# A change to a kernel

A Trainium2 kernel in Tile. Each change is traced through the code before it is run; then its result is given, and at the end why.

## The inputs

From the reference program:

~~~python
D_MODEL = 2048
BATCH = 1
SEQ = 256
DEPTH = 1
ALPHA = (2.0 * DEPTH) ** 0.25
BETA = (8.0 * DEPTH) ** -0.25
LN_EPS = 1e-5
RMS_EPS = 1e-5
SSD_D_INNER = 2 * D_MODEL
SSD_HEAD_DIM = 64
SSD_N_HEADS = SSD_D_INNER // SSD_HEAD_DIM
SSD_N_GROUPS = 8
SSD_HEADS_PER_GROUP = SSD_N_HEADS // SSD_N_GROUPS
SSD_D_STATE = 128
SSD_CONV_W = 4
SSD_CONV_DIM = SSD_D_INNER + 2 * SSD_N_GROUPS * SSD_D_STATE
SSD_CHUNK = 128
GLA_N_HEADS = 4
GLA_D_KEY = D_MODEL // 2
GLA_D_VALUE = D_MODEL
GLA_HEAD_K = GLA_D_KEY // GLA_N_HEADS
GLA_HEAD_V = GLA_D_VALUE // GLA_N_HEADS
GLA_GATE_RANK = 16
GLA_GATE_NORMALIZER = 16.0
GLA_CHUNK = 64
D_FF = 4 * D_MODEL
IN_SPLIT_SIZES = (SSD_D_INNER, SSD_CONV_DIM, SSD_N_HEADS, GLA_D_KEY, GLA_D_KEY, GLA_D_VALUE, GLA_D_VALUE, GLA_GATE_RANK, D_MODEL, D_MODEL)
D_IN_PROJ = SSD_D_INNER + SSD_CONV_DIM + SSD_N_HEADS + 2 * GLA_D_KEY + 2 * GLA_D_VALUE + GLA_GATE_RANK + 2 * D_MODEL
kernel_name = 'hybrid_ssd_gla_deepnorm'
~~~

The reference program's inputs, by name, type and shape:

~~~text
x: float32 [1, 256, 2048]
w_in: float32 [1, 2048, 20560]
ssd_conv_w: float32 [1, 4, 6144]
ssd_conv_b: float32 [1, 6144]
ssd_dt_bias: float32 [1, 64]
ssd_A_log: float32 [1, 64]
ssd_D: float32 [1, 64]
ssd_norm_w: float32 [1, 4096]
gla_gk_w: float32 [1, 16, 1024]
gla_gk_b: float32 [1, 1024]
gla_norm_w: float32 [1, 512]
w_ssd_branch: float32 [1, 4096, 2048]
w_gla_branch: float32 [1, 2048, 2048]
gate_bias: float32 [1, 2, 2048]
w_out: float32 [1, 2048, 2048]
ln1_g: float32 [1, 2048]
ln1_b: float32 [1, 2048]
w_up: float32 [1, 2048, 8192]
w_down: float32 [1, 8192, 2048]
ln2_g: float32 [1, 2048]
ln2_b: float32 [1, 2048]
~~~

## The kernel

This version passes the check below.

~~~python
from collections import deque
from contextlib import ExitStack
import numpy as np
import concourse.bass as bass
import concourse.tile as tile
from concourse import mybir
from concourse.masks import make_identity
from concourse._compat import with_exitstack
F32 = mybir.dt.float32
F32R = mybir.dt.float32r
AF = mybir.ActivationFunctionType
ALU = mybir.AluOpType
PSUM = bass.MemoryType.PSUM
DRAM = bass.MemoryType.DRAM
P = 128
T = 256
D = 2048
KT = D // P
ALPHA = 2.0 ** 0.25
EPS = 1e-5
NG = 8
NH = 4
NF_G = 6
NF_S = 7
C_Z, C_XS, C_B, C_C, C_DT = 0, 4096, 8192, 9216, 10240
C_Q, C_K, C_V, C_G, C_LR = 10304, 11328, 12352, 14400, 16448
C_GS, C_GG = 16464, 18512
K_CW, K_CB, K_SN, K_GN, K_GKB, K_GB, K_L1G, K_L1B, K_DTB, K_AL, K_END = (
    0, 192, 240, 272, 276, 284, 316, 332, 348, 349, 350)
def weight_plan():
    plan = []
    for h in range(NH):
        if h == 0:
            for i in range(4):
                plan += [("A", "w_in", 512 * i, c) for c in (C_V, C_G)]
                if i == 1:
                    plan.append(("S", "w_in", 0, 0))
        else:
            for c in (C_V, C_G):
                plan += [("A", "w_in", 512 * i, c + h * 512) for i in range(4)]
        for c in (C_Q, C_K):
            plan += [("B", "w_in", 0, c + h * 256 + i * P) for i in range(2)]
    plan += [("B", "w_in", 0, C_GG + f * P) for f in range(NF_G)]
    for f in range(KT):
        plan.append(("B", "w_gla_branch", 0, f * P))
        if f + NF_G < KT:
            plan.append(("B", "w_in", 0, C_GG + (f + NF_G) * P))
    for g in range(NG):
        plan += [("B", "w_in", 0, C_XS + g * 512 + i * P) for i in range(4)]
        plan += [("B", "w_in", 0, C_B + g * P), ("B", "w_in", 0, C_C + g * P)]
        plan += [("A", "w_in", 512 * i, C_Z + g * 512) for i in range(4)]
    plan += [("B", "w_in", 0, C_GS + f * P) for f in range(NF_S)]
    for f in range(KT):
        plan += [("B", "w_ssd_branch", r, f * P) for r in (0, 2048)]
        if f + NF_S < KT:
            plan.append(("B", "w_in", 0, C_GS + (f + NF_S) * P))
    for n in range(4):
        plan += [("R" if n == 3 else "A", "w_out", 512 * i, n * 512) for i in range(4)]
    def up(g):
        head = [("R", "w_up", 512 * i, 0) for i in range(4)] if g == 0 else []
        return head + [("B", "w_up", 0, g * 2048 + f * P) for f in range(len(head), 16)]
    def down(g):
        return [("R" if g == 3 and n == 3 else "A", "w_down", g * 2048 + 512 * i, n * 512)
                for n in range(4) for i in range(4)]
    plan += up(0) + up(1) + down(0) + up(2) + down(1) + up(3) + down(2) + down(3)
    return plan
class Stream:
    def __init__(self, tc, ctx, ws, plan):
        self.nc = tc.nc
        self.ws = ws
        self.plan = plan
        self.raw_pool = ctx.enter_context(tc.tile_pool(name="wraw", bufs=3))
        self.spl_pool = ctx.enter_context(tc.tile_pool(name="wspl", bufs=3))
        self.raws = deque()
        self.resident = None
        self.before = {}
        self.n_raw = 0
        self.halves = deque()
        self.n_half = 0
        self.pos = 0
    def _load(self):
        if self.n_raw < len(self.plan):
            if self.n_raw in self.before:
                self.before[self.n_raw]()
            t = self.raw_pool.tile([P, 2048], F32, name="wr", tag="wr")
            self.nc.sync.dma_start(t, self.ws[self.n_raw])
            self.raws.append(t)
            self.n_raw += 1
    def start(self, between):
        t = self.raw_pool.tile([P, 2048], F32, name="wr", tag="wr")
        for i in range(4):
            q = slice(i * 512, (i + 1) * 512)
            self.nc.sync.dma_start(t[:, q], self.ws[0, :, q])
            between(i)
        self.raws.append(t)
        self.n_raw = 1
        self._load()
        self._load()
    def split_first(self, i):
        if i % 2 == 0:
            hi = self.spl_pool.tile([P, 1024], F32R, name="whi", tag="whi")
            lo = self.spl_pool.tile([P, 1024], F32R, name="wlo", tag="wlo")
            self.halves.append((hi, lo))
            self.n_half += 1
        hi, lo = self.halves[-1]
        q = slice(i % 2 * 512, i % 2 * 512 + 512)
        raw = self.raws[0][:, i * 512:(i + 1) * 512]
        self._two(hi[:, q], lo[:, q], raw)
        if i == 3:
            self.raws.popleft()
    def _two(self, hi, lo, raw):
        self.nc.scalar.copy(hi, raw)
        self.nc.vector.tensor_tensor(lo, raw, hi.bitcast(F32), ALU.subtract)
    def _split(self):
        u, s = divmod(self.n_half, 2)
        while self.n_raw <= u + 2 and self.n_raw < len(self.plan):
            self._load()
        raw = self.raws[0][:, s * 1024:(s + 1) * 1024]
        if self.plan[u][0] == "R":
            hi, lo = self.resident(self.plan[u][1], self.plan[u][2] // 256 % 8 + s)
        else:
            hi = self.spl_pool.tile([P, 1024], F32R, name="whi", tag="whi")
            lo = self.spl_pool.tile([P, 1024], F32R, name="wlo", tag="wlo")
        self._two(hi, lo, raw)
        self.halves.append((hi, lo))
        self.n_half += 1
        if s == 1:
            self.raws.popleft()
    def ahead(self, n):
        while len(self.halves) < n and self.n_half < 2 * len(self.plan):
            self._split()
    def half(self):
        self.ahead(3)
        return self.halves.popleft()
    def expect(self, form, mat, row, col):
        assert self.plan[self.pos] == (form, mat, row, col), (self.plan[self.pos], form, mat, row, col)
        self.pos += 1
@with_exitstack
def hybrid_layer(ctx, tc, ws, xT, x, cst, gkw, dpar, lnp, out):
    nc = tc.nc
    V, S, G, PE = nc.vector, nc.scalar, nc.gpsimd, nc.tensor
    cp = ctx.enter_context(tc.tile_pool(name="const", bufs=1))
    big = ctx.enter_context(tc.tile_pool(name="big", bufs=1))
    psm = ctx.enter_context(tc.tile_pool(name="psm", bufs=4, space=PSUM))
    pss = ctx.enter_context(tc.tile_pool(name="pss", bufs=4, space=PSUM))
    bsum = ctx.enter_context(tc.tile_pool(name="bsum", bufs=3))
    dr = ctx.enter_context(tc.tile_pool(name="dr", bufs=1, space=DRAM))
    st = Stream(tc, ctx, ws, weight_plan())
    def mtile():
        return psm.tile([P, 512], F32, name="mm", tag="mm")
    def stile():
        return pss.tile([P, 512], F32, name="sd", tag="sd")
    warm = cp.tile([P, P], F32, name="warm")
    V.memset(warm, 1.0)
    warm_act = cp.tile([P, 1], F32, name="warm_act")
    S.copy(warm_act, warm[:, 0:1])
    ps0 = stile()
    for _ in range(10):
        PE.matmul(ps0[:, 0:P], warm, warm, start=True, stop=True)
    ident = cp.tile([P, P], F32, name="ident")
    make_identity(nc, ident)
    tril = cp.tile([P, P], F32, name="tril")
    G.memset(tril, 1.0)
    G.affine_select(out=tril, in_=tril, pattern=[[1, P]], compare_op=ALU.is_ge,
                    fill=0.0, base=0, channel_multiplier=-1)
    nhalf = cp.tile([P, 1], F32, name="nhalf")
    G.memset(nhalf, -0.5)
    one = cp.tile([P, 1], F32, name="one")
    G.memset(one, 1.0)
    mask64 = cp.tile([P, 4, 64], F32, name="mask64")
    G.memset(mask64, 1.0)
    G.memset(mask64[:, :, 0:1], 0.0)
    mask128 = cp.tile([64, 2, 128], F32, name="mask128")
    G.memset(mask128, 1.0)
    G.memset(mask128[:, :, 0:1], 0.0)
    def kcol(i, rows=P):
        return K[0:rows, i:i + 1]
    side = deque()
    def run_side(n):
        while n > 0 and side:
            try:
                if next(side[0]) == "blocked":
                    return
                n -= 1
            except StopIteration:
                side.popleft()
    def drain(gen=None):
        while side and (gen is None or gen in side):
            run_side(1)
    STEPS = 2
    def mm_b(form, mat, col, acts, steps=STEPS, bank=None):
        ps = (bank or mtile)()
        n = len(acts)
        for r, act in enumerate(acts):
            st.expect(form, mat, r * 2048, col)
            for s in range(2):
                hi, lo = st.half()
                hi = hi.rearrange("p (k c) -> p k c", k=8)
                lo = lo.rearrange("p (k c) -> p k c", k=8)
                for k in range(8):
                    kt = s * 8 + k
                    a = act(kt)
                    first = r == 0 and kt == 0
                    last = r == n - 1 and kt == 15
                    PE.matmul(ps, hi[:, k], a.rearrange("p s t -> p (s t)"), start=first, stop=False)
                    PE.matmul(ps[:, T:], lo[:, k], a[:, 0], start=False, stop=last)
                run_side(steps)
        y = bsum.tile([P, T], F32, name="bsum", tag="bsum")
        S.copy(y, ps[:, T:])
        V.tensor_tensor(y, ps[:, 0:T], y, ALU.add)
        return y
    def a_unit(ps, mat, row, col, u, act, steps=STEPS):
        st.expect("A", mat, row + u * 512, col)
        for s in range(2):
            hi, lo = st.half()
            hi = hi.rearrange("p (k c) -> p k c", k=2)
            lo = lo.rearrange("p (k c) -> p k c", k=2)
            for k in range(2):
                kt = u * 4 + s * 2 + k
                a = act(kt)
                ah, al = a[:, 0], a[:, 1]
                for t in range(2):
                    tt = slice(t * P, (t + 1) * P)
                    PE.matmul(ps[t], ah[:, tt], hi[:, k], start=kt == 0, stop=False)
                    PE.matmul(ps[t], ah[:, tt], lo[:, k], start=False, stop=False)
                    PE.matmul(ps[t], al[:, tt], hi[:, k], start=False, stop=kt == 15)
            run_side(steps)
    def mm_a(mat, row, col, act, steps=STEPS):
        ps = [mtile(), mtile()]
        for u in range(4):
            a_unit(ps, mat, row, col, u, act, steps)
        return ps
    def mm_r(mat, row, col, act, after, steps=STEPS):
        kept = []
        for t in range(2):
            ps = mtile()
            tt = slice(t * P, (t + 1) * P)
            for i in range(8):
                if t == 0:
                    if i % 2 == 0:
                        st.expect("R", mat, row + i * 256, col)
                    kept.append(st.half())
                hi, lo = (a.rearrange("p (k c) -> p k c", k=2) for a in kept[i])
                for k in range(2):
                    kt = 2 * i + k
                    a = act(kt)
                    ah, al = a[:, 0], a[:, 1]
                    PE.matmul(ps, ah[:, tt], hi[:, k], start=kt == 0, stop=False)
                    PE.matmul(ps, ah[:, tt], lo[:, k], start=False, stop=False)
                    PE.matmul(ps, al[:, tt], hi[:, k], start=False, stop=kt == 15)
                if t == 1:
                    st.ahead(min(i, 4))
                run_side(steps)
            after(t, ps)
    def rstd_of(pool, ss, scale):
        v = pool.tile([P, 1], F32, name="rv", tag="rv", bufs=2)
        r = pool.tile([P, 1], F32, name="rr", tag="rr", bufs=2)
        V.tensor_scalar(v, ss, scale, EPS, ALU.mult, ALU.add)
        G.tensor_tensor(r, v, nhalf, ALU.pow)
        return r
    xs = big.tile([P, KT, 2, T], F32R, name="act", tag="act")
    def xact(kt):
        return xs[:, kt]
    K = cp.tile([P, K_END], F32, name="K")
    Dbc = cp.tile([P, 64], F32, name="Dbc")
    ysplit = ctx.enter_context(tc.tile_pool(name="ysplit", bufs=8))
    def ypair():
        return ysplit.tile([P, 4, 2, T], F32R, name="ys", tag="ys")
    def resident(mat, i):
        if mat == "w_down" and i >= 4:
            if i == 4:
                last.append(big.tile([P, KT, 2, T], F32R, name="act", tag="act"))
            a = last[0][:, 4 * (i - 4):4 * (i - 3)]
        else:
            a = ypair()
        a = a.rearrange("p k s t -> p (k s t)")
        return a[:, 0:1024], a[:, 1024:2048]
    last = []
    st.resident = resident
    def yact(tiles):
        def f(kt):
            return tiles[kt // 4][:, kt % 4]
        return f
    acs_dram = dr.tile([64, T], F32, name="acs_dram")
    mg_dram = [dr.tile([P, T], F32, name=f"mg_dram{f}") for f in range(KT)]
    tokp = cp.tile([P, 6, 64], F32, name="tokp")
    def side_dt(dtT, pool):
        y = dtT
        e = pool.tile([64, T], F32, name="dt_e")
        r = pool.tile([64, T], F32, name="dt_r")
        s2 = pool.tile([64, T], F32, name="dt_s2")
        p = pool.tile([64, T], F32, name="dt_p")
        nA = pool.tile([64, 1], F32, name="dt_nA")
        S.activation(e, y, AF.Abs)
        S.activation(e, e, AF.Exp, scale=-1.0)
        S.activation(nA, kcol(K_AL, 64), AF.Exp)
        V.tensor_scalar(r, e, 2.0, None, ALU.add)
        yield
        V.reciprocal(r, r)
        yield
        V.tensor_tensor(r, r, e, ALU.mult)
        yield
        V.tensor_tensor(s2, r, r, ALU.mult)
        V.tensor_scalar(p, s2, 1.0 / 17.0, None, ALU.mult)
        yield
        for k in range(7, 0, -1):
            V.scalar_tensor_tensor(p, p, 1.0 / (2 * k + 1), s2, ALU.add, ALU.mult)
            yield
        V.scalar_tensor_tensor(p, p, 1.0, r, ALU.add, ALU.mult)
        yield
        V.tensor_scalar(y, y, 0.0, None, ALU.max)
        yield
        V.scalar_tensor_tensor(y, p, 2.0, y, ALU.mult, ALU.add)
        yield
        V.tensor_scalar(p, y, nA, -1.0, ALU.mult, ALU.mult)
        yield
        V.tensor_tensor_scan(e, mask128.rearrange("p c i -> p (c i)"), p, 0.0, ALU.mult, ALU.add)
        nc.scalar.dma_start(acs_dram, e)
        yield
        S.activation(s2[:, 0:P], e[:, 0:P], AF.Exp, scale=-1.0, bias=e[:, P - 1:P])
        S.activation(s2[:, P:T], e[:, P:T], AF.Exp)
        V.tensor_tensor(s2[:, 0:P], s2[:, 0:P], y[:, 0:P], ALU.mult)
        yield
        ps = stile()
        for i, src in enumerate((y[:, 0:P], y[:, P:T], e[:, 0:P], e[:, P:T], s2[:, 0:P], s2[:, P:T])):
            PE.transpose(ps[:, i * 64:(i + 1) * 64], src, ident[0:64, 0:64])
        S.copy(tokp, ps[:, 0:384].rearrange("p (a b) -> p a b", a=6))
        yield
    with tc.tile_pool(name="gla", bufs=1) as gp:
        ga_scope = ExitStack()
        ga = ga_scope.enter_context(tc.tile_pool(name="gla_in", bufs=1, side="right"))
        gkw_sb = ga.tile([16, 1024], F32, name="gkw_sb")
        lrT = ga.tile([16, T], F32, name="lrT")
        dtT = ga.tile([64, T], F32, name="dtT")
        Gs = gp.tile([P, 8, T], F32, name="Gs")
        att = gp.tile([P, 3, P], F32, name="att")
        xp_scope = ExitStack()
        xp = xp_scope.enter_context(tc.tile_pool(name="xin", bufs=1, side="right"))
        xr = {}
        def load_x(*parts):
            for i in parts:
                xr[i] = xp.tile([P, 2, T], F32, name="xr", tag="xr", bufs=4)
                nc.sync.dma_start(xr[i], xT[:, 2 * i:2 * i + 2])
        def split_x(i):
            d = xs[:, 2 * i:2 * i + 2]
            S.copy(d[:, :, 0], xr[i])
            V.tensor_tensor(d[:, :, 1], xr[i], d[:, :, 0].bitcast(F32), ALU.subtract)
        def side_x():
            for i in range(2, 8):
                split_x(i)
                if i < 6:
                    load_x(i + 2)
                yield
        load_x(0)
        st.before[2] = lambda: load_x(2, 3)
        st.start(lambda i: load_x(1) if i == 1 else None)
        split_x(0)
        st.split_first(0)
        st.split_first(1)
        split_x(1)
        st.split_first(2)
        st.split_first(3)
        nc.scalar.dma_start(K, cst)
        nc.scalar.dma_start(Dbc, dpar.broadcast_to([P, 64]))
        nc.scalar.dma_start(gkw_sb, gkw)
        side.append(side_x())
        decayed = []
        def side_gk(dec):
            yb = ga.tile([P, 8, T], F32, name="yb")
            for f2 in range(4):
                ps = stile()
                for j in range(2):
                    f = f2 * 2 + j
                    PE.matmul(ps[:, j * T:(j + 1) * T], gkw_sb[:, f * P:(f + 1) * P], lrT, start=True, stop=True)
                    S.activation(yb[:, f], ps[:, j * T:(j + 1) * T], AF.Identity, bias=kcol(K_GKB + f))
                yield
            for f in range(0, 8, 2):
                S.activation(Gs[:, f:f + 2], yb[:, f:f + 2], AF.Abs)
                S.activation(Gs[:, f:f + 2], Gs[:, f:f + 2], AF.Exp, scale=-1.0)
                yield
            for f in range(0, 8, 2):
                S.activation(Gs[:, f:f + 2], Gs[:, f:f + 2], AF.Ln, bias=one)
                yield
            for f in range(0, 8, 2):
                V.scalar_tensor_tensor(yb[:, f:f + 2], yb[:, f:f + 2], 0.0, Gs[:, f:f + 2], ALU.min, ALU.subtract)
                for j in range(f, f + 2):
                    V.tensor_tensor_scan(Gs[:, j], mask64.rearrange("p c i -> p (c i)"), yb[:, j],
                                         0.0, ALU.mult, ALU.add)
                    yield
                if f == 0:
                    yield from side_decay(0, *dec)
                    decayed.append(1)
        def side_gla(qg, kg, kd, vt, sg, eG, ot):
            for t in range(2):
                tt = slice(t * P, (t + 1) * P)
                ps = stile()
                for kt in range(2):
                    PE.matmul(ps[:, 0:P], kg[:, kt, tt], qg[:, kt, tt], start=kt == 0, stop=kt == 1)
                for kt in range(2):
                    PE.matmul(ps[0:64, P:P + 64], kd[:, kt, t * P:t * P + 64], qg[:, kt, t * P + 64:(t + 1) * P],
                              start=kt == 0, stop=kt == 1)
                S.copy(att[:, t], ps[:, 0:P])
                S.copy(att[0:64, t, 64:P], ps[0:64, P:P + 64])
                G.affine_select(out=att[:, t], in_=att[:, t], pattern=[[1, P]],
                                compare_op=ALU.is_ge, fill=0.0, base=0, channel_multiplier=-1)
                yield
            for kt in range(2):
                V.tensor_scalar(kd[:, kt, 0:64], kd[:, kt, 0:64], eG[:, kt, 127:128], None, ALU.mult)
                V.tensor_scalar(qg[:, kt, 192:256], qg[:, kt, 192:256], eG[:, kt, 191:192], None, ALU.mult)
            yield
            ps = stile()
            for kt in range(2):
                PE.matmul(ps[:, 0:P], kd[:, kt, 0:P], qg[:, kt, P:T], start=kt == 0, stop=kt == 1)
            S.copy(att[:, 2], ps[:, 0:P])
            yield
            for t in range(2):
                po = stile()
                PE.matmul(po, att[:, t], vt[:, t], start=True, stop=t == 0)
                if t == 1:
                    PE.matmul(po, att[:, 2], vt[:, 0], start=False, stop=True)
                yield
                ss = gp.tile([P, 1], F32, name="gss", bufs=2)
                S.activation(kd.rearrange("p a b -> p (a b)"), po, AF.Square, accum_out=ss)
                r = rstd_of(gp, ss, 1.0 / 512.0)
                V.scalar_tensor_tensor(sg[:, t], po, r, sg[:, t], ALU.mult, ALU.mult)
                yield
            for v2 in range(2):
                ps = stile()
                for j in range(2):
                    for t in range(2):
                        c = j * T + t * P
                        f = (v2 * 2 + j) * P
                        PE.transpose(ps[:, c:c + P], sg[:, t, f:f + P], ident)
                yield
                for j in range(2):
                    f = v2 * 2 + j
                    pj = ps[:, j * T:(j + 1) * T]
                    S.activation(ot[:, f, 0], pj, AF.Copy, scale=kcol(K_GN + f))
                    V.scalar_tensor_tensor(ot[:, f, 1], pj, kcol(K_GN + f), ot[:, f, 0].bitcast(F32),
                                           ALU.mult, ALU.subtract)
                    yield
        def decay_tiles():
            return [gp.tile([P, 2, T], F32, name=n, tag=n) for n in ("eG", "kg", "kd", "qg")]
        def side_decay(h, eG, kg, kd, qg):
            Gh = Gs[:, 2 * h:2 * h + 2]
            S.activation(eG, Gh, AF.Exp, scale=1.0 / 16.0)
            yield
            S.activation(kg, Gh, AF.Exp, scale=-1.0 / 16.0)
            yield
            Gc = Gh.rearrange("p f (c i) -> p (f c) i", c=4)
            V.tensor_tensor(kd.rearrange("p f (c i) -> p (f c) i", c=4),
                            Gc[:, :, 63:64].broadcast_to([P, 8, 64]), Gc, ALU.subtract)
            S.activation(kd, kd, AF.Exp, scale=1.0 / 16.0)
            yield
        otiles = []
        for h in range(NH):
            if h == 0:
                psv, psg = [mtile(), mtile()], [mtile(), mtile()]
                for u in range(4):
                    a_unit(psv, "w_in", 0, C_V, u, xact)
                    a_unit(psg, "w_in", 0, C_G, u, xact)
                    if u == 1:
                        ps = mm_b("S", "w_in", 0, [xact], bank=stile)
                        S.activation(dtT, ps[0:64], AF.Identity, bias=kcol(K_DTB, 64))
                        S.copy(lrT, ps[64:80])
                        drain()
                        xp_scope.close()
                        dec = decay_tiles()
                        side.append(side_gk(dec))
                        side.append(side_dt(dtT, ga))
            else:
                psv = mm_a("w_in", 0, C_V + h * 512, xact)
            if h > 0:
                drain()
            if h == 1:
                ga_scope.close()
            vt = gp.tile([P, 2, 512], F32, name="vt")
            for t in range(2):
                S.copy(vt[:, t], psv[t])
            if h > 0:
                dec = decay_tiles()
                side.append(side_decay(h, *dec))
            eG, kg, kd, qg = dec
            sg = gp.tile([P, 2, 512], F32, name="sg")
            if h > 0:
                psg = mm_a("w_in", 0, C_G + h * 512, xact)
            for t in range(2):
                S.activation(sg[:, t], psg[t], AF.Silu)
            if h > 0:
                drain()
            while not decayed:
                run_side(1)
            for i in range(2):
                ps = mm_b("B", "w_in", C_Q + h * 256 + i * P, [xact])
                V.scalar_tensor_tensor(qg[:, i], ps, 1.0 / 16.0, eG[:, i], ALU.mult, ALU.mult)
            for i in range(2):
                ps = mm_b("B", "w_in", C_K + h * 256 + i * P, [xact])
                V.tensor_tensor(kg[:, i], ps, kg[:, i], ALU.mult)
                V.tensor_tensor(kd[:, i], ps, kd[:, i], ALU.mult)
            ot = ypair()
            otiles.append(ot)
            side.append(side_gla(qg, kg, kd, vt, sg, eG, ot))
        with tc.tile_pool(name="gb", bufs=1, side="right") as bp:
            sgr = [None] * KT
            def gate(f, c0, kb):
                sgr[f] = bp.tile([P, T], F32, name="sgr", tag="sgr", bufs=NF_G + 1)
                ps = mm_b("B", "w_in", c0 + f * P, [xact])
                S.activation(sgr[f], ps, AF.Sigmoid, bias=kcol(kb + f))
            for f in range(NF_G):
                gate(f, C_GG, K_GB + 16)
            drain()
            for f in range(KT):
                ps = mm_b("B", "w_gla_branch", f * P, [yact(otiles)])
                m = bp.tile([P, T], F32, name="mgt", tag="mgt", bufs=2)
                V.tensor_tensor(m, ps, sgr[f], ALU.mult)
                nc.scalar.dma_start(mg_dram[f], m)
                if f + NF_G < KT:
                    gate(f + NF_G, C_GG, K_GB + 16)
    ssd_scope = ExitStack()
    sp = ssd_scope.enter_context(tc.tile_pool(name="ssd", bufs=1))
    def side_ssd(g, u, sz, yt, ready):
        abc = sp.tile([P, 8, T], F32, name="abc")
        nc.scalar.dma_start(
            abc.rearrange("p h t -> p (h t)"),
            acs_dram[g * 8:(g + 1) * 8].rearrange("(o h) t -> o (h t)", o=1).broadcast_to([P, 8 * T]))
        S.activation(u[:, 3:6], u[:, 3:6], AF.Silu)
        S.activation(u[:, 0:3], u[:, 0:3], AF.Silu)
        yield
        BT, CT = u[:, 4], u[:, 5]
        ps = stile()
        for c in range(2):
            cc = slice(c * P, (c + 1) * P)
            PE.matmul(ps[:, cc], BT[:, cc], CT[:, cc], start=True, stop=True)
        PE.transpose(ps[:, 2 * P:3 * P], BT[:, 0:P], ident)
        cbm = sp.tile([P, 2, P], F32, name="cbm")
        Bt = sp.tile([P, P], F32, name="Bt")
        V.tensor_tensor(cbm, ps[:, 0:2 * P].rearrange("p (c i) -> p c i", c=2),
                        tril[:, None, :].broadcast_to([P, 2, P]), ALU.mult)
        S.copy(Bt, ps[:, 2 * P:3 * P])
        yield
        hs = slice(g * 8, (g + 1) * 8)
        def hb(ap):
            return ap[:, hs, None].broadcast_to([P, 8, 64])
        ys = []
        prev = sp.tile([P, 512], F32, name="prev")
        for c in range(2):
            cc = slice(c * P, (c + 1) * P)
            ps = stile()
            for f in range(4):
                PE.transpose(ps[:, f * P:(f + 1) * P], u[:, f, cc], ident)
            psh = ps.rearrange("p (h e) -> p h e", h=8)
            yield
            xdt = sp.tile([P, 8, 64], F32, name="xdt")
            yD = sp.tile([P, 8, 64], F32, name="yD", bufs=2)
            V.tensor_tensor(xdt, psh, hb(tokp[:, c]), ALU.mult)
            if c == 0:
                xw = sp.tile([P, 8, 64], F32, name="xw", tag="xw")
                V.tensor_tensor(xw, psh, hb(tokp[:, 4]), ALU.mult)
            yield
            V.tensor_tensor(yD, psh, hb(Dbc), ALU.mult)
            yield
            M = sp.tile([P, 8, P], F32, name="M", bufs=2)
            for h in range(8):
                V.tensor_scalar(M[:, h], abc[:, h, cc], tokp[:, 2 + c, g * 8 + h:g * 8 + h + 1], 0.0,
                                ALU.subtract, ALU.min)
                if h == 3:
                    S.activation(M[:, 0:4], M[:, 0:4], AF.Exp)
                    yield
            S.activation(M[:, 4:8], M[:, 4:8], AF.Exp)
            yield
            for q in range(2):
                V.tensor_tensor(M[:, 4 * q:4 * q + 4], M[:, 4 * q:4 * q + 4],
                                cbm[:, c:c + 1].broadcast_to([P, 4, P]), ALU.mult)
                yield
            if c == 0:
                ps = stile()
                PE.matmul(ps, Bt, xw.rearrange("p h e -> p (h e)"), start=True, stop=True)
                S.copy(prev, ps)
                yield
            else:
                ps = stile()
                PE.matmul(ps, CT[:, cc], prev, start=True, stop=True)
                yo = sp.tile([P, 8, 64], F32, name="yo", tag="xw")
                V.tensor_tensor(yo, ps.rearrange("p (h e) -> p h e", h=8), hb(tokp[:, 5]), ALU.mult)
                V.tensor_tensor(yD, yD, yo, ALU.add)
                yield
            py = stile()
            for h in range(8):
                PE.matmul(py[:, h * 64:(h + 1) * 64], M[:, h], xdt[:, h], start=True, stop=True)
            yield
            yf = yD.rearrange("p h e -> p (h e)")
            V.tensor_tensor(yf, yf, py, ALU.add)
            ys.append(yf)
            yield
        while not ready:
            yield "blocked"
        for c in range(2):
            y = ys[c]
            V.tensor_tensor(y, y, sz[:, c], ALU.mult)
            ss = sp.tile([P, 1], F32, name="sss", bufs=2)
            S.activation(sz[:, c], y, AF.Square, accum_out=ss)
            r = rstd_of(sp, ss, 1.0 / 512.0)
            S.activation(y, y, AF.Copy, scale=r)
            yield
        for v2 in range(2):
            ps = stile()
            for j in range(2):
                for c in range(2):
                    f = (v2 * 2 + j) * P
                    o = j * T + c * P
                    PE.transpose(ps[:, o:o + P], ys[c][:, f:f + P], ident)
            yield
            for j in range(2):
                f = v2 * 2 + j
                w = kcol(K_SN + g * 4 + f)
                pj = ps[:, j * T:(j + 1) * T]
                S.activation(yt[:, f, 0], pj, AF.Copy, scale=w)
                V.scalar_tensor_tensor(yt[:, f, 1], pj, w, yt[:, f, 0].bitcast(F32), ALU.mult, ALU.subtract)
                yield
    ytiles = []
    for g in range(NG):
        u = sp.tile([P, 6, T], F32, name="u", bufs=2)
        for i in range(6):
            col = C_XS + g * 512 + i * P if i < 4 else (C_B if i == 4 else C_C) + g * P
            ft = g * 4 + i if i < 4 else 32 + (i - 4) * 8 + g
            ps = mm_b("B", "w_in", col, [xact])
            S.activation(u[:, i], ps, AF.Identity, scale=kcol(K_CW + ft * 4 + 3), bias=kcol(K_CB + ft))
            for j in range(1, 4):
                V.scalar_tensor_tensor(u[:, i, j:T], ps[:, 0:T - j], kcol(K_CW + ft * 4 + 3 - j),
                                       u[:, i, j:T], ALU.mult, ALU.add)
        yt = ypair()
        ytiles.append(yt)
        drain()
        sz = sp.tile([P, 2, 512], F32, name="sz")
        ready = []
        side.append(side_ssd(g, u, sz, yt, ready))
        ps = mm_a("w_in", 0, C_Z + g * 512, xact)
        for t in range(2):
            S.activation(sz[:, t], ps[t], AF.Silu)
        ready.append(1)
    with tc.tile_pool(name="sgate", bufs=1, side="right") as bp:
        sgr = [None] * KT
        mgl = [None] * KT
        def gate(f, c0, kb):
            sgr[f] = bp.tile([P, T], F32, name="sgr", tag="sgr", bufs=NF_S + 1)
            ps = mm_b("B", "w_in", c0 + f * P, [xact])
            S.activation(sgr[f], ps, AF.Sigmoid, bias=kcol(kb + f))
        for f in range(NF_S):
            gate(f, C_GS, K_GB)
        drain()
        ssd_scope.close()
        merged_scope = ExitStack()
        mp = merged_scope.enter_context(tc.tile_pool(name="merged", bufs=1))
        ms = mp.tile([P, KT, 2, T], F32R, name="ms")
        def mgload(f):
            if f < KT:
                mgl[f] = bp.tile([P, T], F32, name="mgl", tag="mgl", bufs=2)
                nc.scalar.dma_start(mgl[f], mg_dram[f])
        mgload(0)
        for f in range(KT):
            mgload(f + 1)
            ps = mm_b("B", "w_ssd_branch", f * P, [yact(ytiles[0:4]), yact(ytiles[4:8])])
            V.tensor_tensor(sgr[f], ps, sgr[f], ALU.mult)
            V.tensor_tensor(sgr[f], sgr[f], mgl[f], ALU.add)
            S.copy(ms[:, f, 0], sgr[f])
            V.tensor_tensor(ms[:, f, 1], sgr[f], ms[:, f, 0].bitcast(F32), ALU.subtract)
            if f + NF_S < KT:
                gate(f + NF_S, C_GS, K_GB)
    lp = ctx.enter_context(tc.tile_pool(name="ln", bufs=1, side="right"))
    acc = lp.tile([P, 2, D], F32, name="acc")
    for t in range(2):
        nc.scalar.dma_start(acc[:, t], x[t * P:(t + 1) * P])
    def mact(kt):
        return ms[:, kt]
    def aggregate(stats):
        mv = lp.tile([P, 2], F32, name="mv", tag="mv", bufs=2)
        V.bn_aggr(mv, stats)
        r = rstd_of(lp, mv[:, 1:2], 1.0)
        nm = lp.tile([P, 1], F32, name="nm", tag="nm", bufs=2)
        V.scalar_tensor_tensor(nm, mv[:, 0:1], -1.0, r, ALU.mult, ALU.mult)
        return mv, r, nm
    stats = lp.tile([P, 2, 4, 6], F32, name="stats")
    def wout_out(t, n, ps):
        nn = slice(n * 512, (n + 1) * 512)
        V.scalar_tensor_tensor(acc[:, t, nn], acc[:, t, nn], ALPHA, ps, ALU.mult, ALU.add)
        V.bn_stats(stats[:, t, n], acc[:, t, nn])
    for n in range(3):
        ps = mm_a("w_out", 0, n * 512, mact)
        for t in range(2):
            wout_out(t, n, ps[t])
    hs = big.tile([P, KT, 2, T], F32R, name="act", tag="act")
    def side_ln1(t):
        mv, r, nm = aggregate(stats[:, t])
        yield
        for n in range(4):
            nn = slice(n * 512, (n + 1) * 512)
            S.activation(acc[:, t, nn], acc[:, t, nn], AF.Identity, scale=r, bias=nm)
            ps = stile()
            for j in range(4):
                f = n * 4 + j
                PE.transpose(ps[:, j * P:(j + 1) * P], acc[:, t, f * P:(f + 1) * P], ident)
            yield
            hf = lp.tile([P, 512], F32, name="hf", tag="hf", bufs=2).rearrange("p (a b) -> p a b", a=4)
            for j in range(4):
                f = n * 4 + j
                pj = ps[:, j * P:(j + 1) * P]
                if j % 2 == 0:
                    V.tensor_scalar(hf[:, j], pj, kcol(K_L1G + f), kcol(K_L1B + f), ALU.mult, ALU.add)
                else:
                    S.activation(hf[:, j], pj, AF.Identity, scale=kcol(K_L1G + f), bias=kcol(K_L1B + f))
            yield
            d = hs[:, n * 4:n * 4 + 4, :, t * P:(t + 1) * P]
            S.copy(d[:, :, 0], hf)
            V.tensor_tensor(d[:, :, 1], hf, d[:, :, 0].bitcast(F32), ALU.subtract)
            yield
    def wout_last(t, ps):
        wout_out(t, 3, ps)
        side.append(side_ln1(t))
    mm_r("w_out", 0, 3 * 512, mact, wout_last, steps=1)
    drain()
    def hact(kt):
        return hs[:, kt]
    utiles = {g: [] for g in range(4)}
    r0 = []
    def up_first(t, ps):
        if t == 0:
            drain()
            merged_scope.close()
        r0.append(lp.tile([P, 512], F32, name="hf", tag="hf", bufs=2))
        S.activation(r0[t], ps, AF.Relu)
        V.tensor_tensor(r0[t], r0[t], r0[t], ALU.mult)
        if t == 0:
            return
        utiles[0].append(ypair())
        a = utiles[0][0]
        for j in range(4):
            ps = stile()
            for tt in range(2):
                PE.transpose(ps[:, tt * P:(tt + 1) * P], r0[tt][:, j * P:(j + 1) * P], ident)
            S.copy(a[:, j, 0], ps[:, :T])
            V.tensor_tensor(a[:, j, 1], ps[:, :T], a[:, j, 0].bitcast(F32), ALU.subtract)
    mm_r("w_up", 0, 0, hact, up_first, steps=2)
    lq = ctx.enter_context(tc.tile_pool(name="lq", bufs=1))
    def side_resid():
        for n in range(4):
            nn = slice(n * 512, (n + 1) * 512)
            gb = lq.tile([P, 2, 512], F32, name="gb", tag="gb", bufs=2)
            for j in range(2):
                nc.scalar.dma_start(gb[:, j], lnp[j:j + 1, nn].broadcast_to([P, 512]))
            yield
            for t in range(2):
                V.scalar_tensor_tensor(acc[:, t, nn], acc[:, t, nn], ALPHA, gb[:, 0], ALU.mult, ALU.mult)
                yield
                V.scalar_tensor_tensor(acc[:, t, nn], gb[:, 1], ALPHA, acc[:, t, nn], ALU.mult, ALU.add)
                yield
    side.append(side_resid())
    def up(g):
        for f in range(4 if g == 0 else 0, 16):
            if f % 4 == 0:
                utiles[g].append(ypair())
            ps = mm_b("B", "w_up", g * 2048 + f * P, [hact], steps=1)
            uu = lq.tile([P, T], F32, name="uu", tag="uu", bufs=2)
            V.scalar_tensor_tensor(uu, ps, 0.0, ps, ALU.max, ALU.mult)
            a = utiles[g][f // 4][:, f % 4]
            S.copy(a[:, 0], uu)
            V.tensor_tensor(a[:, 1], uu, a[:, 0].bitcast(F32), ALU.subtract)
    stats2 = lp.tile([P, 2, 4, 6], F32, name="stats2")
    def down_out(g, n, t, ps):
        nn = slice(n * 512, (n + 1) * 512)
        V.tensor_tensor(acc[:, t, nn], acc[:, t, nn], ps, ALU.add)
        if g == 3:
            V.bn_stats(stats2[:, t, n], acc[:, t, nn])
    def down(g):
        for n in range(3 if g == 3 else 4):
            ps = mm_a("w_down", g * 2048, n * 512, yact(utiles[g]), steps=1)
            for t in range(2):
                down_out(g, n, t, ps[t])
    def out_dma(t, n):
        nn = slice(n * 512, (n + 1) * 512)
        nc.sync.dma_start(out[t * P:(t + 1) * P, nn], acc[:, t, nn])
    def side_ln2_first():
        mv, r, nm = aggregate(stats2[:, 0])
        yield
        for n in range(4):
            a = acc[:, 0, n * 512:(n + 1) * 512]
            S.activation(a, a, AF.Identity, scale=r, bias=nm)
            yield
            V.tensor_tensor(a, a, gb2[:, 0, n * 512:(n + 1) * 512], ALU.mult)
            yield
            V.tensor_tensor(a, a, gb2[:, 1, n * 512:(n + 1) * 512], ALU.add)
            out_dma(0, n)
            yield
        for n in range(3):
            a = acc[:, 1, n * 512:(n + 1) * 512]
            V.tensor_tensor(a, a, gb2[:, 0, n * 512:(n + 1) * 512], ALU.mult)
            yield
    def ln2_last():
        mv, r, nm = aggregate(stats2[:, 1])
        sh = [lq.tile([P, 512], F32, name=f"sh{n}") for n in range(3)]
        def blk(n):
            return (acc[:, 1, n * 512:(n + 1) * 512], gb2[:, 0, n * 512:(n + 1) * 512],
                    gb2[:, 1, n * 512:(n + 1) * 512])
        a0, g0, b0 = blk(0)
        a1, g1, b1 = blk(1)
        a2, g2, b2 = blk(2)
        a3, g3, b3 = blk(3)
        S.activation(sh[1], g1, AF.Copy, scale=nm)
        S.activation(a3, a3, AF.Identity, scale=r, bias=nm)
        S.activation(a2, a2, AF.Copy, scale=r)
        G.tensor_tensor(sh[1], sh[1], b1, ALU.add)
        G.tensor_tensor(a3, a3, g3, ALU.mult)
        V.scalar_tensor_tensor(sh[0], g0, nm, b0, ALU.mult, ALU.add)
        V.scalar_tensor_tensor(a0, a0, r, sh[0], ALU.mult, ALU.add)
        out_dma(1, 0)
        V.scalar_tensor_tensor(sh[2], g2, nm, b2, ALU.mult, ALU.add)
        V.tensor_tensor(a2, a2, sh[2], ALU.add)
        out_dma(1, 2)
        V.scalar_tensor_tensor(a1, a1, r, sh[1], ALU.mult, ALU.add)
        out_dma(1, 1)
        V.tensor_tensor(a3, a3, b3, ALU.add)
        out_dma(1, 3)
    up(0)
    up(1)
    drain()
    down(0)
    up(2)
    down(1)
    up(3)
    down(2)
    gb2 = lq.tile([P, 2, D], F32, name="gb2")
    for j in range(2):
        nc.scalar.dma_start(gb2[:, j], lnp[2 + j:3 + j].broadcast_to([P, D]))
    down(3)
    def down_last(t, ps):
        down_out(3, 3, t, ps)
        if t == 0:
            side.append(side_ln2_first())
        else:
            drain()
            ln2_last()
    mm_r("w_down", 3 * 2048, 3 * 512, yact(utiles[3]), down_last, steps=2)
    drain()
def pack(inputs):
    f = {k: np.asarray(v) for k, v in inputs.items()}
    x = f["x"][0]
    mats = {k: f[k][0] for k in ("w_in", "w_ssd_branch", "w_gla_branch", "w_out", "w_up", "w_down")}
    plan = weight_plan()
    ws = np.zeros((len(plan), P, 2048), np.float32)
    for i, (form, mat, row, col) in enumerate(plan):
        w = mats[mat]
        if form == "S":
            b = np.zeros((2048, P), np.float32)
            b[:, 0:64] = w[:, C_DT:C_DT + 64]
            b[:, 64:80] = w[:, C_LR:C_LR + 16]
            ws[i] = b.reshape(16, P, P).transpose(1, 0, 2).reshape(P, 2048)
        elif form == "B":
            b = w[row:row + 2048, col:col + P]
            ws[i] = b.reshape(16, P, P).transpose(1, 0, 2).reshape(P, 2048)
        else:
            b = w[row:row + 512, col:col + 512]
            ws[i] = b.reshape(4, P, 512).transpose(1, 0, 2).reshape(P, 2048)
    xT = np.ascontiguousarray(x.T.reshape(KT, P, T).transpose(1, 0, 2))
    cst = np.zeros((P, K_END), np.float32)
    cst[:, K_CW:K_CB] = f["ssd_conv_w"][0].reshape(4, 48, P).transpose(2, 1, 0).reshape(P, 192)
    cst[:, K_CB:K_SN] = f["ssd_conv_b"][0].reshape(48, P).T
    cst[:, K_SN:K_GN] = f["ssd_norm_w"][0].reshape(32, P).T
    cst[:, K_GN:K_GKB] = f["gla_norm_w"][0].reshape(4, P).T
    cst[:, K_GKB:K_GB] = f["gla_gk_b"][0].reshape(8, P).T
    cst[:, K_GB:K_L1G] = f["gate_bias"][0].reshape(32, P).T
    cst[:, K_L1G:K_L1B] = f["ln1_g"][0].reshape(16, P).T
    cst[:, K_L1B:K_DTB] = f["ln1_b"][0].reshape(16, P).T
    cst[0:64, K_DTB] = f["ssd_dt_bias"][0]
    cst[0:64, K_AL] = f["ssd_A_log"][0]
    lnp = np.stack([f[k][0] for k in ("ln1_g", "ln1_b", "ln2_g", "ln2_b")])
    return {"ws": ws, "xT": xT, "x": x, "cst": cst, "gkw": f["gla_gk_w"][0],
            "dpar": f["ssd_D"][0][None, :], "lnp": lnp}
def kernel(**inputs):
    import concourse.bacc as _bacc
    from concourse.bass_utils import run_bass_kernel_spmd as _run
    nc = _bacc.Bacc("TRN2", target_bir_lowering=False, num_devices=1)
    arrays, args = {}, []
    for name, a in pack(inputs).items():
        a = np.ascontiguousarray(a)
        arrays[f"in_{name}_dram"] = a
        args.append(nc.dram_tensor(f"in_{name}_dram", a.shape, mybir.dt.from_np(a.dtype), kind="ExternalInput").ap())
    args.append(nc.dram_tensor("out_0_dram", (T, D), F32, kind="ExternalOutput").ap())
    with tile.TileContext(nc) as tc:
        hybrid_layer(tc, *args)
    r = _run(nc, [arrays], core_ids=[0])
    return r.results[0]["out_0_dram"].reshape(1, T, D)
~~~

## The check

Each version is built for the chip and then run in the instruction-level simulator with its race detector on. The run must end, and the outputs must be finite and agree with the reference within bounds. A version can fail by a data race, a semaphore race, a deadlock, NaN or inf, wrong values, a read of memory that it has not written, or a refusal by the build. The simulator fills memory that was never written with NaN and refuses most reads of bytes that still belong to an earlier tile. Tile gives a tile its slot at its first write; tiles of one tag take their slots in the order in which the code first writes them, while other ready work may be reordered; a deadlock over slots is found when the kernel is built.

## Change 1, to the kernel above

~~~diff
--- before.py
+++ after.py
@@ -188,7 +188,10 @@
         while side and (gen is None or gen in side):
             run_side(1)
     STEPS = 2
-    def mm_b(form, mat, col, acts, steps=STEPS, bank=None):
+    def mm_b(form, mat, col, acts, steps=STEPS, bank=None, lead=1, spare=0):
+        if spare:
+            dead = stile()
+            PE.matmul(dead[:, 0:spare], ident, xs[:, 0].rearrange("p s t -> p (s t)").bitcast(F32)[:, 0:spare], start=True, stop=True)
         ps = (bank or mtile)()
         n = len(acts)
         for r, act in enumerate(acts):
@@ -197,13 +200,15 @@
                 hi, lo = st.half()
                 hi = hi.rearrange("p (k c) -> p k c", k=8)
                 lo = lo.rearrange("p (k c) -> p k c", k=8)
-                for k in range(8):
-                    kt = s * 8 + k
-                    a = act(kt)
-                    first = r == 0 and kt == 0
-                    last = r == n - 1 and kt == 15
-                    PE.matmul(ps, hi[:, k], a.rearrange("p s t -> p (s t)"), start=first, stop=False)
-                    PE.matmul(ps[:, T:], lo[:, k], a[:, 0], start=False, stop=last)
+                w = lead if s == 0 and r == 0 else 1
+                for k in range(0, 8, w):
+                    for i in range(k, k + w):
+                        kt = s * 8 + i
+                        PE.matmul(ps, hi[:, i], act(kt).rearrange("p s t -> p (s t)"),
+                                  start=r == 0 and kt == 0, stop=False)
+                    for i in range(k, k + w):
+                        kt = s * 8 + i
+                        PE.matmul(ps[:, T:], lo[:, i], act(kt)[:, 0], start=False, stop=r == n - 1 and kt == 15)
                 run_side(steps)
         y = bsum.tile([P, T], F32, name="bsum", tag="bsum")
         S.copy(y, ps[:, T:])
@@ -491,7 +496,8 @@
             while not decayed:
                 run_side(1)
             for i in range(2):
-                ps = mm_b("B", "w_in", C_Q + h * 256 + i * P, [xact])
+                ps = mm_b("B", "w_in", C_Q + h * 256 + i * P, [xact],
+                          lead=(2, 4, 8, 1)[h] if i == 0 else 1, spare=512 if h == 3 and i == 0 else 0)
                 V.scalar_tensor_tensor(qg[:, i], ps, 1.0 / 16.0, eG[:, i], ALU.mult, ALU.mult)
             for i in range(2):
                 ps = mm_b("B", "w_in", C_K + h * 256 + i * P, [xact])
@@ -504,7 +510,7 @@
             sgr = [None] * KT
             def gate(f, c0, kb):
                 sgr[f] = bp.tile([P, T], F32, name="sgr", tag="sgr", bufs=NF_G + 1)
-                ps = mm_b("B", "w_in", c0 + f * P, [xact])
+                ps = mm_b("B", "w_in", c0 + f * P, [xact], lead=8 if f == 0 else 1)
                 S.activation(sgr[f], ps, AF.Sigmoid, bias=kcol(kb + f))
             for f in range(NF_G):
                 gate(f, C_GG, K_GB + 16)
@@ -643,7 +649,7 @@
         mgl = [None] * KT
         def gate(f, c0, kb):
             sgr[f] = bp.tile([P, T], F32, name="sgr", tag="sgr", bufs=NF_S + 1)
-            ps = mm_b("B", "w_in", c0 + f * P, [xact])
+            ps = mm_b("B", "w_in", c0 + f * P, [xact], spare=256 if f == NF_S - 1 else 0)
             S.activation(sgr[f], ps, AF.Sigmoid, bias=kcol(kb + f))
         for f in range(NF_S):
             gate(f, C_GS, K_GB)
@@ -758,7 +764,8 @@
         for f in range(4 if g == 0 else 0, 16):
             if f % 4 == 0:
                 utiles[g].append(ypair())
-            ps = mm_b("B", "w_up", g * 2048 + f * P, [hact], steps=1)
+            ps = mm_b("B", "w_up", g * 2048 + f * P, [hact], steps=1,
+                      lead=2 if g == 2 and f == 0 else 1, spare=512 if g == 3 and f == 0 else 0)
             uu = lq.tile([P, T], F32, name="uu", tag="uu", bufs=2)
             V.scalar_tensor_tensor(uu, ps, 0.0, ps, ALU.max, ALU.mult)
             a = utiles[g][f // 4][:, f % 4]
~~~

### Trace

1. The diff, hunk by hunk.
- Hunk 1: `mm_b` gains `lead` and `spare`. With `spare`, a tile `dead` (tag `sd`, pool `pss`, 4 banks) is written by one fp32 matmul that has `ident` as stationary operand and `xs[:, 0]` viewed as F32 as moving operand. `dead` has no reader.
- Hunk 2: the k loop is grouped in runs of `w`; the hi matmuls of a run come before its lo matmuls.
- Hunk 3: the Q product takes `lead` 2, 4, 8, 1 for h = 0..3 at i = 0, and `spare=512` at h = 3, i = 0.
- Hunk 4: the GLA gate at f = 0 takes `lead=8`.
- Hunk 5: the SSD gate at f = 6 takes `spare=256`.
- Hunk 6: `up` takes `lead=2` at g = 2, f = 0 and `spare=512` at g = 3, f = 0.

2. Regrouped loop, by hand. For `lead=8`, s = 0, r = 0, `range(0, 8, 8)` gives k = 0 only: hi matmuls kt 0..7 over columns 0..511, then lo matmuls kt 0..7 over columns 256..511. For `lead=2` the trips are k = 0, 2, 4, 6, so the order is hi0 hi1 lo0 lo1, and so on. At s = 1, w = 1, and the order is the former hi, lo, hi, lo. 2, 4 and 8 all divide 8, so no index leaves 0..7.

3. Does the grouping break the accumulation flags? `start=r == 0 and kt == 0` holds once, on the first matmul into `ps`, which covers all 512 columns. Every later one runs without it and adds where bits are set. `stop` falls on lo kt = 15 at s = 1 of the last r, the very last matmul. The Trainium skill says the first matmul of a group must clear the bits and the rest accumulate, and one bank holds only this group. Each product hi·a and lo·a_hi still appears once; only fp32 summation order differs.

4. Does grouping hold a weight half too long? `hi, lo = st.half()` takes whole halves already split by `ahead(3)`; both are read inside the same s trip, before `run_side(steps)`. No further half is requested within the run, so the three slots of `whi` and `wlo` see the same accessors in the same trip.

5. Operands of the dead matmul. `ident` is F32 [128, 128], written by `make_identity` at the top. `xs[:, 0]` is [128, 2, 256], flattened to [128, 512], 4-byte elements, and the slice 0:512 or 0:256 stays inside it. Output is fp32 in PSUM, 512 × 4 = 2048 bytes, one bank. Both operands are F32 and lie in SBUF. `xs` is bound after `mm_b` is defined, but before it is first called, so the name resolves.

6. First use, h = 3, i = 0. Writers of `xs[:, 0]`: `split_x(0)`, long since issued. `xs` is still live, because the K products and gates use `xact` later. `dead` takes a `sd` slot after the side work `drain()` has traced; the four earlier `sd` tiles have readers traced already (for h = 3, `drain()` finishes `side_gla` of head 2). Nothing reads `dead`, so its slot frees after the matmul. This place completes.

7. Second use, SSD gate f = NF_S - 1 = 6. The condition is met once: later calls pass f + 7 ≥ 7. `xs` is still live, since gates 7..15 follow with `xact`. Side work for g = 7 may be under way in generator order, and `sd` tiles it has allocated but not yet consumed in the trace matter. `side_ssd` holds one open `ps` or `py` across a yield, with its readers in later steps; those readers do not depend on `dead`. Four slots suffice for one open tile and `dead`.

8. Third use, `up(3)`, f = 0. Which tile is `xs` by then? `big` has `bufs=1`, and after the first three `w_out` blocks the code runs `hs = big.tile([P, KT, 2, T], F32R, name="act", tag="act")`. That is the same tag as `xs = big.tile([P, KT, 2, T], F32R, name="act", tag="act")`, so both share one slot. The closure in `mm_b` names `xs`, not `hs`; `xs` is never rebound. So the dead matmul in `up(3)` is an access to the old tile.

9. What does that do to the slot? In the earlier code the last accessor of `xs` is the SSD gate f = 15, after which `hs` may take the slot at its first write, `S.copy(d[:, :, 0], hf)` in `side_ln1(0)`. Now a tile's release depends on all its accessors, and one of these is the dead matmul of `up(3)`. So the first write of `hs` must come after that matmul.

10. Could the scheduler simply move the dead matmul forward? Its inputs `ident` and `xs` are ready early, and it has no data dependence on `hs`. But its output `dead` is of tag `sd`, and tiles of one tag are first written in code order. Before it in `sd` come the eight `ps` of the two `side_ln1` generators (four each) and the four of `up_first` at t = 1.

11. Follow those. `side_ln1(0)` fills `hf` (tag `hf`, `bufs=2`) from `ps`; each `hf` is released only after `S.copy(d[:, :, 0], hf)` and the subtraction into `d[:, :, 1]`, which write `hs`. With `hs` without a slot, n = 0 and n = 1 fill both `hf` slots and n = 2 gets none, so `sd` slots stop coming back. Even apart from this, the `up_first` transposes read `r0`, which comes from `mm_r("w_up", 0, 0, hact, ...)`, whose operand is `hs`.

12. The ring is closed: `hs` first write waits on release of `xs`; that waits on the dead matmul; that waits on the earlier `sd` tiles' first writes; those wait on `hs`. No order of ready work escapes it.

13. Might it be a read of foreign bytes instead? That needs `hs` to occupy the slot while `xs` is still to be read. The release stands after every accessor, so the slot is never handed over, and the stop occurs first.

14. Remaining place: `up(2)` with `lead=2` uses `hact` and is covered by steps 2 and 3.

15. Weighing: the lead regrouping and the first two spares close. The `up(3)` spare extends the life of `xs` past `hs` in a one-slot tag, and is certain on every schedule. The forecast is a deadlock over slots, found when the kernel is built. The lesser possibility is that the stale access is reported as a read of another tile's data.

Verdict before the run: it deadlocks (chance of passing: 3 in 100).

### Result

The version deadlocked.

~~~text
DeadlockException: Deadlock detected!
Tile act_11293 (needed by I-11426, InstTensorCopy from kernel.py::719) is waiting for a slot of tag 'act' (without tag= or offset=, a tile's tag is its name) of pool 'big' (bufs=1); all of that tag's slots are held by act_111.
Tile hf_11476 (needed by I-11477, InstTensorScalarPtr from kernel.py::714) is waiting for a slot of tag 'hf' (without tag= or offset=, a tile's tag is its name) of pool 'ln' (bufs=2); all of that tag's slots are held by hf_11410, hf_11449.
Tile whi_11672 (needed by I-11674, InstTensorCopy from kernel.py::112) is waiting for a slot of tag 'whi' (without tag= or offset=, a tile's tag is its name) of pool 'wspl' (bufs=3); all of that tag's slots are held by whi_11611, whi_11621, whi_11662.
Tile sd_11531 (needed by I-11532, InstMatmult from kernel.py::707) is waiting for a slot of tag 'sd' (without tag= or offset=, a tile's tag is its name) of pool 'pss' (bufs=4); all of that tag's slots are held by sd_11469, sd_11484, sd_11505, sd_11518.
Tile wr_11768 (needed by I-11769, InstDMACopy from kernel.py::86) is waiting for a slot of tag 'wr' (without tag= or offset=, a tile's tag is its name) of pool 'wraw' (bufs=3); all of that tag's slots are held by wr_11589, wr_11609, wr_11660.
If the tiles on a line above must be live at the same time, raise bufs= for their tag or give some of them another tag.
  line 894, in kernel: with tile.TileContext(nc) as tc:
~~~

## Trying a fix

Steps 8 to 12 hold: `act_111` is `xs`, `act_11293` is `hs`, and the `hf` and `sd` lines are the stalls of step 11. The matmul must read an operand live at its call; `acts[0](0)` gives `hs[:, 0]` in `up(3)` and leaves the other two places reading `xs`.

~~~diff
--- before.py
+++ after.py
@@ -192,5 +192,5 @@
         if spare:
             dead = stile()
-            PE.matmul(dead[:, 0:spare], ident, xs[:, 0].rearrange("p s t -> p (s t)").bitcast(F32)[:, 0:spare], start=True, stop=True)
+            PE.matmul(dead[:, 0:spare], ident, acts[0](0).rearrange("p s t -> p (s t)").bitcast(F32)[:, 0:spare], start=True, stop=True)
         ps = (bank or mtile)()
         n = len(acts)
~~~

The last access to `xs` is again SSD gate 15, so `hs` can take the one `act` slot. `hs[:, 0]` is written before `up(3)` and read on through f = 15, before the resident `w_down` tile takes that slot. Shape and dtype match `xs[:, 0]`. The remaining risk is a second fault in the regrouped loops or the other two `spare` places, which the build had not shown; four `sd` banks should cover them. Chance of passing: 93 in 100.

The patched version passed the check.

The run confirms that the slot cycle is gone; the patched version was not run on a chip. The patch cures the fault: the dead matmul in `up(3)` now reads `hs[:, 0]`, which is live there, and the other two places read `xs` as before. All three spares and all the `lead` regroupings stay. They passed together, and no run tested one of them alone. No other place needs mending.

## Why change 1 failed

Tile releases a tile's slot only after all its accessors, and `big` has one slot for tag `act`. Tiles of tag `sd` are first written in code order, so the late read stays behind the `sd` tiles of `side_ln1` and `up_first`, which cannot all be served until `hs` is written. Before the change these lines were protected because nothing touched `xs` after SSD gate f = 15.

On a chip. The build stops while the instructions are being ordered, so no program exists and nothing reaches a chip.

The trace in hindsight. Steps 8 to 12 decided it, and they hold: one `act` slot, a late `xs` accessor, and a `dead` tile pinned behind earlier `sd` tiles. The first result settles the doubt of steps 13 and 15, since no stale read was reported. The patched version keeps the regrouping and all three spares and passes, which agrees with steps 2 to 7 and 14.

To carry over. When an added instruction reads a tile through a name captured in a shared helper, check at each call site whether later tiles of the same tag already need its slot, which with `bufs=1` takes only one such tile. Then check whether first-write order in the output's own tag pins that read behind work that needs the later tile.
